# Two-layer modulated trunk with causal attention, state-space mixing and convolutional feed-forward

A Trainium2 kernel in Tile, and a series of changes to it. Each change is traced through the code, then its result is given.

The kernel keeps the activations `x` in SBUF as eight [128, 512] tiles and runs attention, a feed-forward layer, a state-space layer, a second feed-forward layer and a final norm over them. Each large product is three matmuls on the high and low parts that `load_w` and the split copies produce, summed in 2 KiB PSUM banks from `mm` (six) or `aux` (two). Attention is a software pipeline: `window(pr, units)` interleaves scores of pair `pr`, transposes and value products of pair `pr - 1`, and projection units. The queue `bgq` computes modulation columns on the Vector engine in the background, and `ssm_prep` is a generator whose pieces are spread through the first feed-forward layer. The scheduler derives semaphore waits from tile accesses and grants slots at first writes, while `issue_after` and `keep_in_program_order` only shape the issue order.

## The inputs

The reference program's inputs, by name, type and shape:

~~~text
x: float32 [1, 512, 1024]
c: float32 [1, 1024]
norm_mix: float32 [2, 1024]
norm_ffn: float32 [2, 1024]
w_mod: float32 [2, 1024, 6144]
b_mod: float32 [2, 6144]
w_qkv: float32 [1, 1024, 3072]
w_o_attn: float32 [1, 1024, 1024]
w_in_ssm: float32 [1, 1024, 1024]
a_re: float32 [1, 64, 64]
a_im: float32 [1, 64, 64]
log_dt: float32 [1, 64]
b_re: float32 [1, 64, 64, 16]
b_im: float32 [1, 64, 64, 16]
c_re: float32 [1, 64, 16, 64]
c_im: float32 [1, 64, 16, 64]
d_skip: float32 [1, 1024]
w_glu: float32 [1, 1024, 1024]
b_glu: float32 [1, 1024]
w_o_ssm: float32 [1, 1024, 1024]
w_up: float32 [2, 1024, 5632]
conv_w: float32 [2, 3, 5632]
conv_b: float32 [2, 5632]
w_down: float32 [2, 2816, 1024]
norm_out: float32 [1024]
w_fin: float32 [1024, 2048]
b_fin: float32 [2048]
~~~

## The kernel

This version passes the check below. Parts that the changes do not touch are left out, as marked.

~~~python
import math
from contextlib import ExitStack, contextmanager
import concourse.bass as bass
import concourse.tile as tile
from concourse import mybir
F32 = mybir.dt.float32
F32R = mybir.dt.float32r
BF16 = mybir.dt.bfloat16
I32 = mybir.dt.int32
AF = mybir.ActivationFunctionType
ALU = mybir.AluOpType
PSUM = bass.MemoryType.PSUM
DRAM = bass.MemoryType.DRAM
P = 128
T = 512
D = 1024
KD = D // P
F = 2816
NF = F // P
NH = 16
HD = 64
NG = 64
NPAIR = NG // 2
CH = 8
NC = T // CH
EPS = 1e-6
NEG = -1.0e30
NW = 5
MIDK = 3
HEADK = 2
UV = 2
NGLU = 4
NU = 4
NPRE = 2
KPRE = 3
NWT = 4
MIDN = 4
TAIL = 3
_COLS = [("c0", KD), ("norm_mix", 2 * KD), ("norm_ffn", 2 * KD), ("b_mod", 96), ("norm_out", KD),
         ("b_fin", 16), ("b_glu", KD), ("conv_w", 2 * 3 * 2 * NF), ("conv_b", 2 * 2 * NF),
         ("d_skip", KD), ("log_dt", NPAIR), ("a_re", NPAIR), ("a_im", NPAIR)]
_OFF = {}
_n = 0
for _k, _w in _COLS:
    _OFF[_k] = _n
    _n += _w
NSMALL = _n
def trunk(tc, I, out, tap=lambda *a: None):
    with ExitStack() as ctx:
        _trunk(ctx, tc, I, out, tap)
def _trunk(ctx, tc, I, out, tap):
    nc = tc.nc
    V, S, G, PE, SP = nc.vector, nc.scalar, nc.gpsimd, nc.tensor, nc.sync
    def pool(name, bufs=1, **kw):
        return ctx.enter_context(tc.tile_pool(name=name, bufs=bufs, **kw))
    cp = pool("const")
    wp = pool("wp")
    xp = pool("xp")
    hp_ = pool("hp")
    np_ = pool("np")
    mm = pool("mm", 6, space=PSUM)
    aux = pool("aux", 2, space=PSUM)
    dram = pool("dram", space=DRAM)
    def bank(p=None, name="ps"):
        p = p or mm
        return p.tile([P, 512], F32, tag="b", name=name)
    x = [xp.tile([P, T], F32, tag=f"x{k}", name=f"x{k}") for k in range(KD)]
    small = cp.tile([P, NSMALL], F32, tag="small", name="small")
    consts = cp.tile([P, 272], F32, tag="consts", name="consts")
    gctx = ExitStack()
    gvp = gctx.enter_context(tc.tile_pool(name="gemv", bufs=1, side="right"))
    cact = gvp.tile([P, D], F32, tag="cact", name="cact")
    junk = gvp.tile([P, D], BF16, tag="junk", name="junk")
    crow = wp.tile([P, D], F32, tag="wraw", bufs=3, name="crow")[0:1, :]
# ... lines 75 to 82 left out
    ones = cp.tile([P, P], F32, tag="ones", name="ones")
    V.memset(ones, 1.0)
    epst = cp.tile([P, 1], F32, tag="epst", name="epst")
    V.memset(epst, EPS)
    identb = cp.tile([P, P], BF16, tag="identb", name="identb")
    maskb = cp.tile([P, P], BF16, tag="maskb", name="maskb")
    V.tensor_copy(identb, ident)
    V.tensor_copy(maskb, maskf)
    def sm(name, i=0, n=KD):
        o = _OFF[name] + i
        return small[:, o:o + n]
    def load_w(src, n=D, l_eng=None, name="w"):
        raw = wp.tile([P, D], F32, tag="wraw", bufs=3, name=name + "_r")
        wh = wp.tile([P, D], F32R, tag="wH", bufs=NW, name=name + "_h")
        wl = wp.tile([P, D], F32R, tag="wL", bufs=NW, name=name + "_l")
        SP.dma_start(raw[:, :n], src)
        S.activation(wh[:, :n], raw[:, :n], AF.Copy)
        (l_eng or V).tensor_tensor(wl[:, :n], raw[:, :n], wh[:, :n].bitcast(F32), ALU.subtract)
        return wh, wl
    def mm3(ps, lhs, rhs, start, stop, pinned=False):
        (ah, al), (bh, bl) = lhs, rhs
        ins = PE.matmul(ps, ah, bh, start=start, stop=False)
        if pinned:
            tc.keep_in_program_order(ins)
        PE.matmul(ps, ah, bl, start=False, stop=False)
        PE.matmul(ps, al, bh, start=False, stop=stop)
    def wk(w, k):
        return w[0][:, k * P:(k + 1) * P], w[1][:, k * P:(k + 1) * P]
    raw = cp.tile([P, 112], F32, tag="modraw", name="modraw")
    mod = cp.tile([P, 112], F32, tag="mod", name="mod")
    G.memset(raw, 0.0)
    def gemv_step(col, pinned=True, w=None):
        if w is None:
            w = gvp.tile([P, D], F32, tag="wg", bufs=2, name=f"wg{col}")
        SP.dma_start(w, I["w_modT"][col * P:(col + 1) * P, :])
        ins = V.scalar_tensor_tensor(junk, w, 1.0, cact, ALU.mult, ALU.mult, accum_out=raw[:, col:col + 1])
        if pinned:
            tc.keep_in_program_order(ins)
    def gemv_fin(col, n=KD):
        b = sm("b_mod", col, n) if col < 96 else sm("b_fin", col - 96, n)
        V.tensor_tensor(mod[:, col:col + n], raw[:, col:col + n], b, ALU.add)
    def mcol(l, v, j):
        return l * 48 + v * 8 + j
    bgq = []
    for l, v in [(0, 2), (0, 3), (0, 4), (0, 5)] + [(1, v) for v in range(6)] + [(2, 0), (2, 1)]:
        for j in range(KD):
            bgq.append((mcol(l, v, j), None))
        bgq.append((None, mcol(l, v, 0)))
    def bg(n):
        while n > 0 and bgq:
            c, f = bgq.pop(0)
            if c is None:
                gemv_fin(f)
            else:
                gemv_step(c)
                n -= 1
        if bgq and bgq[0][0] is None:
            gemv_fin(bgq.pop(0)[1])
    def scale_of(name, l, base):
        a = cp.tile([P, KD], F32, tag=f"A{name}{l}", name=f"A{name}{l}")
        V.scalar_tensor_tensor(a, mod[:, base:base + KD], 1.0, sm(name, l * KD), ALU.add, ALU.mult)
        return a
    HALF = (slice(0, T // 2), slice(T // 2, T))
    FULL = slice(0, T)
    def new_acc():
        return np_.tile([P, T], F32, tag="acc", bufs=1, name="acc")
    def acc_sq(acc, k, cr=FULL):
        if k == 0:
            S.activation(acc[:, cr], x[0][:, cr], AF.Square)
        else:
            sq = np_.tile([P, T], F32, tag="sq", bufs=2, name="sq")
            S.activation(sq[:, cr], x[k][:, cr], AF.Square)
            V.tensor_tensor(acc[:, cr], acc[:, cr], sq[:, cr], ALU.add)
    def rstd_new(acc):
        return dict(acc=acc, ps=bank(aux, "stat"), dg=np_.tile([P, T], F32, tag="dg", bufs=1, name="dg"), bc={})
    def pe_pin(ins):
        tc.keep_in_program_order(ins)
    def sqrt_table(acc):
        warm = np_.tile([P, 1], F32, tag="warm", bufs=1, name="warm")
        tc.keep_in_program_order(S.activation(warm, acc[:, 0:1], AF.Sqrt, scale=1.0 / D))
    def rstd_stat(R, cr, pinned=False):
        t0, t1 = cr.start // P, cr.stop // P
        ps, dg = R["ps"], R["dg"]
        for i in range(t0, t1):
            ins = PE.matmul(ps[:, i:i + 1], R["acc"][:, i * P:(i + 1) * P], ones[:, 0:1], start=True, stop=True)
            if pinned:
                pe_pin(ins)
        v, sd, y, t = (np_.tile([P, 4], F32, tag=g, bufs=2, name=g)[:, :t1 - t0] for g in ("nv", "nsd", "ny", "ntm"))
        S.activation(sd, ps[:, t0:t1], AF.Sqrt, bias=epst, scale=1.0 / D)
# ... lines 172 to 178 left out
    def rstd_bc(R, cr, pl, pinned=False):
        bc = bank(pl, "rbc")
        ins = PE.matmul(bc[:, cr], ones, R["dg"][:, cr], start=True, stop=True)
        if pinned:
            pe_pin(ins)
        R["bc"][cr.start] = bc
    def new_h():
        hh = [hp_.tile([P, T], F32R, tag=f"hH{k}", name=f"hH{k}") for k in range(KD)]
        hl = [hp_.tile([P, T], F32R, tag=f"hL{k}", name=f"hL{k}") for k in range(KD)]
        return hh, hl
    pin = {}
    def half_cols(ap, cr):
        return ap.rearrange("p (j c) -> p j c", j=CH)[:, :, cr.start // CH:cr.stop // CH]
    def norm_tile(h, k, bc, a, b, cr=FULL, perm=False):
        n = cr.stop - cr.start
        t = np_.tile([P, T], F32, tag="nt1", bufs=2, name="nt1")[:, :n]
        u = np_.tile([P, T], F32, tag="nt2", bufs=1, name="nt2")[:, :n]
# ... lines 196 to 205 left out
        act = S.activation(hh, src, AF.Identity, bias=b[:, k:k + 1], scale=a[:, k:k + 1])
        eng = V if k < UV and cr.start == 0 else G
        pin["pool"] = eng.tensor_scalar(u, src, a[:, k:k + 1], b[:, k:k + 1], ALU.mult, ALU.add)
        dve = V.tensor_tensor(hl, u, hf, ALU.subtract)
        if first:
            pin["head"] = [act, pin["pool"], dve]
    @contextmanager
    def behind_head():
        with ExitStack() as st:
            for ins in pin["head"]:
                st.enter_context(tc.issue_after(ins.ins))
            yield
    def resid(mt, ps, gate, cr, acc2, perm):
        xs, pv = x[mt][:, cr], ps[:, cr]
        if perm:
            xs = xs.rearrange("p (c j) -> p j c", j=CH)
            pv = half_cols(ps, cr)
        V.scalar_tensor_tensor(xs, pv, gate, xs, ALU.mult, ALU.add)
        if acc2 is not None:
            acc_sq(acc2, mt, cr)
    def out_proj(wsrc, rhs, gcol, acc2, nm, tail=TAIL, perm=False, n=D, after=lambda: None, part=()):
        nk = len(rhs)
        whole = KD - (tail if acc2 is not None else 0)
        def cols(ap, cr):
            return half_cols(ap, cr) if perm and cr != FULL else ap[:, cr]
        def run(ps, w, cr, mid=None, k0=0):
            for k in range(k0, nk):
                mk = MIDK if nk > 6 else MIDN
                if mid and k == mk:
                    mid()
                mm3(cols(ps, cr), wk(w, k), (cols(rhs[k][0], cr), cols(rhs[k][1], cr)), k == 0, k == nk - 1, bool(mid) and k == mk)
        def gate(mt):
            return mod[:, gcol + mt:gcol + mt + 1]
        for mt in range(whole):
            if mt < len(part):
                w, ps, k0 = part[mt]
            else:
                w, ps, k0 = load_w(wsrc(mt), n=n, name=f"{nm}{mt}"), bank(name=f"{nm}{mt}"), 0
            run(ps, w, FULL, k0=k0)
            resid(mt, ps, gate(mt), FULL, acc2, perm)
            after()
        ws = [(mt, load_w(wsrc(mt), n=n, name=f"{nm}{mt}"), bank(name=f"{nm}{mt}")) for mt in range(whole, KD)]
        if acc2 is None:
            return None
        sqrt_table(acc2)
        R = rstd_new(acc2)
        ca, cb = HALF
        for mt, w, ps in ws:
            run(ps, w, ca)
            resid(mt, ps, gate(mt), ca, acc2, perm)
        rstd_stat(R, ca)
        for mt, w, ps in ws:
            run(ps, w, cb, mid=(lambda: rstd_bc(R, ca, aux, True)) if mt == KD - 1 else None)
            resid(mt, ps, gate(mt), cb, acc2, perm)
        return R
    def ffn(l, R, prep=None):
# ... lines 262 to 265 left out
        with ExitStack() as fc:
            fp = fc.enter_context(tc.tile_pool(name=f"ffn{l}", bufs=1, reuse_waits="tile"))
            def up_w(i, s):
                r = (l * 2 * NF + 2 * i + s) * P
                return load_w(I["w_up"][r:r + P, :], name=f"up{l}_{i}_{s}", l_eng=G if i < 2 else V), bank(name=f"up{l}_{i}_{s}")
            def conv(i, s, ps):
                mt = s * NF + i
                ca = fp.tile([P, T], F32, tag=f"ca{s}", bufs=2, name=f"ca{s}")
                cw = _OFF["conv_w"] + l * 3 * 2 * NF + mt
                cb = _OFF["conv_b"] + l * 2 * NF + mt
                tapw = [small[:, cw + q * 2 * NF:cw + q * 2 * NF + 1] for q in range(3)]
                S.activation(ca, ps, AF.Identity, bias=small[:, cb:cb + 1], scale=tapw[2])
                V.scalar_tensor_tensor(ca[:, 1:], ps[:, :T - 1], tapw[1], ca[:, 1:], ALU.mult, ALU.add)
                V.scalar_tensor_tensor(ca[:, 2:], ps[:, :T - 2], tapw[0], ca[:, 2:], ALU.mult, ALU.add)
                return ca
            def glu(i, j, cg, cv):
                S.activation(cg, cg, AF.Silu)
                m = fp.tile([P, T], F32, tag="gm", bufs=1, name="gm")
                V.tensor_tensor(m, cg, cv, ALU.mult)
                gh = fp.tile([P, T], F32R, tag=f"gH{j}", name=f"gH{i}")
                gl = fp.tile([P, T], F32R, tag=f"gL{j}", name=f"gL{i}")
                S.activation(gh, m, AF.Copy)
                V.tensor_tensor(gl, m, gh.bitcast(F32), ALU.subtract)
                return gh, gl
            i0 = 0
            step = None
            for gi, gn in enumerate((8, 8, 6)):
                gs = []
                i = i0
                if gi == 0:
                    hd = [(q, s) + up_w(q, s) for q in range(2) for s in range(2)]
                    for cr in HALF:
                        for k in range(KD):
                            if cr.start == 0 and k == 2:
                                rstd_stat(R, HALF[1], True)
                            if cr.start == 0 and k == 6:
                                rstd_bc(R, HALF[1], mm, True)
                            norm_tile(h, k, R["bc"][cr.start], a, b, cr)
                            for _, _, w, ps in hd:
# ... lines 305 to 307 left out
                    i = 2
                    step = prep(fc) if prep else (lambda: None)
                for i in range(i, i0 + gn):
                    av = []
                    for s in range(2):
                        with behind_head() if i < 4 else ExitStack():
                            w, ps = up_w(i, s)
                        for k in range(KD):
                            mm3(ps, wk(w, k), (h[0][k], h[1][k]), k == 0, k == KD - 1)
                        av.append(conv(i, s, ps))
                    gs.append(glu(i, i - i0, *av))
                    bg(3)
                    step()
                def after():
                    bg(1)
                    step()
                R2 = out_proj(lambda mt: I["w_down"][(l * KD + mt) * P:(l * KD + mt + 1) * P, i0 * P:(i0 + gn) * P], gs, mcol(l, 5, 0),
                         acc2 if gi == 2 else None, f"dn{l}_{gi}_", tail=TAIL, n=gn * P, after=after)
                i0 += gn
            while step():
                pass
        return R2
    def attention(acc):
        with ExitStack() as ac:
            ap = ac.enter_context(tc.tile_pool(name="attn", bufs=1, reuse_waits="tile"))
            R = rstd_new(acc)
            rstd_stat(R, FULL)
            rstd_bc(R, FULL, aux)
            psb = R["bc"][0]
            rb = np_.tile([P, T], F32, tag="sq", bufs=2, name="rb")
            S.activation(rb, psb, AF.Copy)
            h = new_h()
            a = cp.tile([P, KD], F32, tag="Amix0", name="Amix0")
            vb = [bank(mm if i < 6 else aux, f"v{i}") for i in range(8)]
            wgs = ap.tile([P, 4, D], F32, tag="vn", name="wgs")
            for k in range(KD):
# ... lines 344 to 347 left out
                V.scalar_tensor_tensor(a[:, k:k + 1], mod[:, mcol(0, 1, k):mcol(0, 1, k) + 1], 1.0, sm("norm_mix", k, 1), ALU.add, ALU.mult)
                norm_tile(h, k, rb if k > 1 else psb, a, mod[:, 0:KD])
                w = load_w(I["w_v"][k * P:(k + 1) * P, :], name=f"wv{k}", l_eng=G)
                for i in range(8):
# ... lines 352 to 354 left out
            vn = ap.tile([P, 4, D], F32, tag="vn", name="vn")
            for i in range(8):
                nb, tt = divmod(i, 4)
                dst = vn[:, tt, nb * 512:(nb + 1) * 512]
                if i % 2:
                    V.tensor_copy(dst, vb[i])
                else:
                    S.activation(dst, vb[i], AF.Copy)
            tap("vn", vn)
# ... lines 364 to 367 left out
            def proj(pr):
                units, r = [], []
                qk[pr] = r
                def unit(s, w, ps, k):
                    mm3(ps, wk(w, k), (h[0][k], h[1][k]), k == 0, k == KD - 1)
                    if k < KD - 1:
                        return
                    if s:
                        th, tl = (ap.tile([P, T], F32R, tag=g, bufs=2, name=f"{g}{pr}") for g in ("kH", "kL"))
                    else:
                        th, tl = (np_.tile([P, T], F32, tag=g, bufs=2, name=f"q_{g}{pr}").bitcast(F32R) for g in ("sq", "nt1"))
                    S.activation(th, ps, AF.Copy)
                    V.tensor_tensor(tl, ps, th.bitcast(F32), ALU.subtract)
                    r.append((th, tl))
                for s, nm in enumerate("qk"):
                    w = load_w(I["w_qk"][(2 * pr + s) * P:(2 * pr + s + 1) * P, :], name=f"w{nm}{pr}", l_eng=G if s else V)
                    ps = bank(name=f"{nm}{pr}")
                    units += [lambda s=s, w=w, ps=ps, k=k: unit(s, w, ps, k) for k in range(KD)]
                return units
            def z_row(pr, i):
                qT, kT = qk[pr]
                if i == 0:
                    wts[pr] = [[None] * 4 for _ in range(2)]
                n = (i + 1) * P
                m = max(n, 2 * P)
                zs = []
                for h2 in range(2):
                    r = slice(h2 * HD, (h2 + 1) * HD)
                    z = bank(aux, f"z{pr}_{i}_{h2}")
                    for qp, kp in ((0, 0), (0, 1), (1, 0)):
                        PE.matmul(z[:, :m], qT[qp][r, i * P:(i + 1) * P], kT[kp][r, :m], start=qp + kp == 0, stop=False)
                    zs.append(z)
                for h2 in range(2):
                    PE.matmul(zs[h2][:, i * P:n], identb, maskb, start=False, stop=True)
                for h2 in range(2):
                    be = ap.tile([P, T], F32, tag="be", bufs=8, name="be")
                    om = ap.tile([P, T + 1], F32, tag="om", bufs=4, name="om")
                    S.activation(be[:, :n], zs[h2][:, :n], AF.Sigmoid, scale=scale)
                    S.activation(om[:, :n], zs[h2][:, :n], AF.Sigmoid, scale=-scale)
                    G.memset(om[:, n:n + 1], 1.0)
                    V.tensor_tensor_scan(om[:, :n][:, ::-1], om[:, :n][:, ::-1], om[:, :n][:, ::-1], 1.0, ALU.mult, ALU.bypass)
                    G.tensor_tensor(be[:, :n], be[:, :n], om[:, 1:n + 1], ALU.mult)
                    wts[pr][h2][i] = be
            wT = {}
            def t_grp(pr, gi):
                js = ((0,), (1,), (2, 3))[gi]
                for h2 in range(2):
                    pt = bank(aux if pr == 7 else mm, name=f"t{pr}_{h2}_{gi}")
                    c = 0
                    for j in js:
                        for i in range(j, 4):
                            PE.transpose(pt[:, c:c + P], wts[pr][h2][i][:, j * P:(j + 1) * P], ident)
                            c += P
                    t = ap.tile([P, T], F32, tag="wT", bufs=NWT, name="wT")
                    if h2:
                        V.tensor_copy(t[:, :c], pt[:, :c])
                    else:
                        S.activation(t[:, :c], pt[:, :c], AF.Copy)
                    wT[pr, h2, gi] = t
            po = {}
            def av(pr, js):
                if 0 in js:
                    po[pr] = bank(name=f"o{pr}")
                for j in js:
                    for h2 in range(2):
                        src = wT[pr, h2, min(j, 2)]
                        src = src[:, 256:384] if j == 3 else src[:, :T - j * P]
                        hd = (2 * pr + h2) * HD
                        PE.matmul(po[pr][h2 * HD:(h2 + 1) * HD, j * P:], vn[:, j, hd:hd + HD], src, start=j == 0, stop=j == 3)
                if 3 in js:
                    o = ap.tile([P, T], F32, tag=f"o{pr}", name=f"oT{pr}")
                    S.activation(o, po[pr], AF.Copy)
                    tap(f"o{pr}", o)
                    oT[pr] = o
            def window(pr, units):
                g = math.ceil(len(units) / 4)
                def fill():
                    for _ in range(min(g, len(units))):
                        units.pop(0)()
                pv = pr - 1
                fill()
                if pv >= 0:
                    t_grp(pv, 0)
                    t_grp(pv, 1)
                if pr < 8:
                    z_row(pr, 0)
                fill()
                if pv >= 0:
                    av(pv, (0, 1))
                    t_grp(pv, 2)
                if pr < 8:
                    z_row(pr, 1)
                fill()
                if pv >= 0:
                    av(pv, (2, 3))
                if pr < 8:
                    z_row(pr, 2)
                fill()
                if pr < 8:
                    z_row(pr, 3)
            for u in proj(0):
                u()
            for pr in range(7):
                window(pr, proj(pr + 1))
                bg(3)
            oh, ol = new_h()
            def split(k):
                S.activation(oh[k], oT[k], AF.Copy)
                V.tensor_tensor(ol[k], oT[k], oh[k].bitcast(F32), ALU.subtract)
            def wsrc(mt):
                return I["w_oa"][mt * P:(mt + 1) * P, :]
            part = [(load_w(wsrc(mt), name=f"wo{mt}"), bank(name=f"wo{mt}")) for mt in range(NPRE)]
            def wo_units(ks):
                return [lambda mt=mt, k=k: mm3(part[mt][1], wk(part[mt][0], k), (oh[k], ol[k]), k == 0, False) for mt in range(NPRE) for k in ks]
            for k in range(6):
                split(k)
            window(7, wo_units(range(KPRE)))
            bg(3)
            split(6)
            window(8, wo_units(range(KPRE, 7)))
            split(7)
            acc2 = new_acc()
            R = out_proj(wsrc, list(zip(oh, ol)), mcol(0, 2, 0), acc2, "wo", part=[(w, ps, 7) for w, ps in part])
        return R
    sB = dram.tile([8, P, 2, 512], F32, tag="sB", name="sB")
    sC = dram.tile([8, P, 2, 4 * 144], F32, tag="sC", name="sC")
    sT = dram.tile([8, P, 8, P], F32, tag="sT", name="sT")
    sR = dram.tile([8, P, 4, 256], F32, tag="sR", name="sR")
    def ssm_prep(fc):
        pp = fc.enter_context(tc.tile_pool(name="prep", bufs=1, reuse_waits="tile"))
        E = G
        def v32(tag, n=NPAIR, dt=F32, bufs=1):
            return pp.tile([P, n], dt, tag=tag, bufs=bufs, name=tag)
        def expo(dst, src, tg):
            xx, k, r, p = (v32(f"e{q}") for q in range(4))
            ki = v32("eki", dt=I32)
            MAGIC = 12582912.0
            V.tensor_scalar(xx, src, -87.0, 88.0, ALU.max, ALU.min)
            V.tensor_scalar(k, xx, 1.4426950408889634, MAGIC, ALU.mult, ALU.add)
            V.tensor_scalar(k, k, MAGIC, None, ALU.subtract)
            V.scalar_tensor_tensor(r, k, -0.693145751953125, xx, ALU.mult, ALU.add)
            V.scalar_tensor_tensor(r, k, -1.4286068203094173e-06, r, ALU.mult, ALU.add)
            cs = [1 / 5040, 1 / 720, 1 / 120, 1 / 24, 1 / 6, 0.5, 1.0]
# ... lines 511 to 516 left out
        def gen():
# ... lines 518 to 527 left out
            MAGIC = 12582912.0
# ... lines 529 to 539 left out
            def cmul(orr, oi, ar, ai, br, bi, t1, t2, e=E):
                e.tensor_tensor(t1, ar, br, ALU.mult)
                e.tensor_tensor(t2, ai, bi, ALU.mult)
                e.tensor_tensor(orr, t1, t2, ALU.subtract)
                e.tensor_tensor(t1, ar, bi, ALU.mult)
                e.tensor_tensor(t2, ai, br, ALU.mult)
                e.tensor_tensor(oi, t1, t2, ALU.add)
            pw = pp.tile([P, 2, 9, NPAIR], F32, tag="pw", name="pw")
# ... lines 548 to 554 left out
            er = pp.tile([P, 6, 2, NPAIR], F32, tag="er", name="er")
            def sq(d, sr, si_):
                cmul(d[:, 0, :], d[:, 1, :], sr, si_, sr, si_, tmp, tmp2)
# ... lines 558 to 582 left out
            pt_ = tc1.enter_context(tc.tile_pool(name="prept", bufs=1, reuse_waits="tile"))
            HP = NPAIR // 2
            for hb in range(2):
                ps_ = slice(hb * HP, (hb + 1) * HP)
                tb = pt_.tile([P, 2, HP, NC], F32, tag="tb", name="tb")
                tt = pt_.tile([P, 2, HP, 32], F32, tag="tt", name="tt")
# ... lines 589 to 596 left out
                def put(slot, ap):
                    SP.dma_start(sR[hb * 4:(hb + 1) * 4, :, slot, :].rearrange("b p n -> p b n"), ap.rearrange("p (b q) c -> p b (q c)", b=4))
                put(0, tb[:, 0])
                put(1, tb[:, 1])
                ns = pt_.tile([P, HP, NC], F32, tag="rho", name="ns")
                E.tensor_scalar(ns, tb[:, 1], -1.0, 0.0, ALU.mult, ALU.add)
                put(2, ns)
                rho = pt_.tile([P, HP, NC], F32, tag="rho", name="rho")
# ... lines 605 to 610 left out
            pb = tc2.enter_context(tc.tile_pool(name="prepb", bufs=1, reuse_waits="tile"))
            kza = pb.tile([P, 2, 112 + P], F32, tag="kz", name="kz")
            E.memset(kza[:, :, :112], 0.0)
            pwb = pp.tile([P, 2, NPAIR, 8], F32, tag="pwb", name="pwb")
# ... lines 615 to 617 left out
            for bi in range(8):
                qs = slice(bi * 4, bi * 4 + 4)
                bc = pb.tile([P, 4, 4, 16], F32, tag="bc", bufs=1, name="bc")
                for q, nm in enumerate(("b_re", "b_im", "c_re", "c_im")):
                    SP.dma_start(bc[:, q, :, :].rearrange("p a b -> p (a b)"), I[nm][:, bi * 64:(bi + 1) * 64])
                def br(ap, n):
                    return ap.rearrange("p (q o) -> p q o", o=1).to_broadcast([P, 4, n])
                bb = pb.tile([P, 2, 4, 16], F32, tag="bb", bufs=2, name="bb")
                t1 = pb.tile([P, 4 * 144], F32, tag="t1", name="t1")
                t2 = pb.tile([P, 4 * 144], F32, tag="t2", name="t2")
                def v3(t, n):
                    return t[:, :4 * n].rearrange("p (q o) -> p q o", q=4)
                cmul(bb[:, 0], bb[:, 1], bc[:, 0], bc[:, 1], br(fr[:, qs], 16), br(fi[:, qs], 16), v3(t1, 16), v3(t2, 16))
                bl = pb.tile([P, 2, 4, 8, 16], F32, tag="bl", name="bl")
                cl = pb.tile([P, 2, 4, 9, 16], F32, tag="cl", name="cl")
                def v4(t, a):
                    return t[:, :4 * a * 16].rearrange("p (q a h) -> p q a h", q=4, a=a)
                def pv(ri):
                    return pwb[:, ri, qs, :].rearrange("p q (a o) -> p q a o", o=1).to_broadcast([P, 4, 8, 16])
                def bv(ri):
                    return bb[:, ri].rearrange("p q (o h) -> p q o h", o=1).to_broadcast([P, 4, 8, 16])
                cmul(bl[:, 0], bl[:, 1], bv(0), bv(1), pv(0), pv(1), v4(t1, 8), v4(t2, 8))
                yield
                def cpv(ri):
                    v = pw[:, ri, :, qs].rearrange("p a q -> p q a")
                    return v.rearrange("p q (a o) -> p q a o", o=1).to_broadcast([P, 4, 9, 16])
                def cv(ri):
                    return bc[:, 2 + ri].rearrange("p q (o h) -> p q o h", o=1).to_broadcast([P, 4, 9, 16])
# ... lines 646 to 654 left out
                bt = pb.tile([P, 2, 512], F32, tag="bt", name="bt")
                for ri in range(2):
                    pt = bank(aux, f"pt{bi}_{ri}")
                    for q in range(4):
                        PE.transpose(pt[:, q * P:(q + 1) * P], bl[:, ri, q].rearrange("p a h -> p (a h)"), ident)
                    S.activation(bt[:, ri, :], pt, AF.Copy)
                SP.dma_start(sB[bi].rearrange("p r n -> p (r n)"), bt.rearrange("p r n -> p (r n)"))
                yield
                bd = pb.tile([P, 2, 4, 32], F32, tag="bd", name="bd")
                E.memset(bd, 0.0)
                for g2 in range(2):
                    rr = slice(g2 * 64, g2 * 64 + 64)
                    E.tensor_copy(bd[rr, :, :, g2 * 16:g2 * 16 + 16], bb[rr])
                pk = bank(aux, f"pk{bi}")
                for ri in range(2):
                    for q in range(4):
                        PE.matmul(pk[q * 32:(q + 1) * 32, :P], bd[:, ri, q, :], cl[:, ri, q, 0:8, :].rearrange("p a h -> p (a h)"), start=ri == 0, stop=ri == 1)
                kz = kza[:, bi % 2, :]
                S.activation(kz[:, 112:], pk[:, :P], AF.Copy)
                V.scalar_tensor_tensor(kz[:, 112:128], delta, sm("d_skip", bi, 1), kz[:, 112:128], ALU.mult, ALU.add)
                for j in range(8):
                    r0 = j * 16
                    SP.dma_start(sT[bi, r0:r0 + 16, :, :].rearrange("h g c -> g h c"), kz[:, 112 - 16 * j:240 - 16 * j])
                yield
            tc2.close()
        g = gen()
        def step():
            try:
                with behind_head(), tc.issue_after(pin["pool"].ins):
                    next(g)
                return True
            except StopIteration:
                return False
        return step
    sU = dram.tile([8, CH, P, NC], F32, tag="sU", name="sU")
    def ssm(R):
        b = mod[:, mcol(1, 0, 0):mcol(1, 0, 0) + KD]
        a = scale_of("norm_mix", 1, mcol(1, 1, 0))
        h = new_h()
        with ExitStack() as zc:
            zp = zc.enter_context(tc.tile_pool(name="ssz", bufs=1, reuse_waits="tile"))
            zf = [zp.tile([P, T], F32, tag=f"z{k}", name=f"z{k}") for k in range(KD)]
            with ExitStack() as sc:
                sp = sc.enter_context(tc.tile_pool(name="ssm", bufs=1, reuse_waits="tile"))
                blk = [dict() for _ in range(8)]
                dense = []
                owed = [0.0, 0.0]
                def tick(cost):
                    owed[0] += cost
                    if dense and owed[0] >= owed[1]:
                        owed[0] -= owed[1]
                        dense.pop(0)()
                def st_load(bi):
                    d = blk[bi]
                    d["B"] = sp.tile([P, 2, 512], F32, tag="pB", bufs=2, name="pB")
                    d["R"] = sp.tile([P, 4, 256], F32, tag="pR", bufs=2, name="pR")
                    d["T"] = sp.tile([P, 8, P], F32, tag="pT", bufs=2, name="pT")
                    d["C"] = sp.tile([P, 2, 4, 144], F32, tag="pC", bufs=2, name="pC")
                    SP.dma_start(d["B"].rearrange("p r n -> p (r n)"), sB[bi].rearrange("p r n -> p (r n)"))
                    SP.dma_start(d["R"].rearrange("p r n -> p (r n)"), sR[bi].rearrange("p r n -> p (r n)"))
                    SP.dma_start(d["T"].rearrange("p r n -> p (r n)"), sT[bi].rearrange("p r n -> p (r n)"))
                    SP.dma_start(d["C"].rearrange("p r q n -> p (r q n)"), sC[bi].rearrange("p r n -> p (r n)"))
                def u_out(bi, ps):
                    d = blk[bi]
                    ut = sp.tile([P, T], F32, tag="ut", bufs=2, name="ut")
                    S.activation(ut, ps, AF.Copy)
                    SP.dma_start(sU[bi].rearrange("j p c -> p j c"), ut.rearrange("p (j c) -> p j c", j=CH))
                    u = d["u"] = sp.tile([P, 8, NC], F32, tag="u", bufs=NU, name="u")
                    SP.dma_start(u.rearrange("p g c -> p (g c)"), sU[bi].rearrange("j (h g) c -> (j h) (g c)", g=8))
                def st_scan(bi):
                    d = blk[bi]
                    u = d["u"]
                    pv = bank(aux, name=f"pv{bi}")
                    for q in range(4):
                        for ri in range(2):
                            for g2 in range(2):
                                PE.matmul(pv[g2 * 64:g2 * 64 + 64, ri * 256 + q * 64:ri * 256 + q * 64 + 64],
                                          d["B"][:, ri, q * P + g2 * 64:q * P + g2 * 64 + 64], u[:, 2 * q + g2, :], start=True, stop=True)
                                tick(0.07)
                    R = d["R"]
                    v2 = pv.rearrange("p (r n) -> p r n", r=2)
                    cosb = R[:, 0:1, :].to_broadcast([P, 2, 256])
                    def tmp(tag):
                        return sp.tile([P, 2, 256], F32, tag=tag, name=tag)
# ... lines 739 to 747 left out
                    st = d["st"] = sp.tile([P, 2, 4, NC], F32, tag="st", bufs=2, name="st")
# ... lines 749 to 752 left out
                def st_out(bi):
                    d = blk[bi]
                    u, st = d["u"], d["st"]
                    py = bank(aux, name=f"py{bi}")
                    for q in range(4):
                        for g2 in range(2):
# ... lines 759 to 767 left out
                    yn = d["yn"] = sp.tile([P, 8, 4, 16], F32, tag="yn", bufs=2, name="yn")
                    S.activation(yn.rearrange("p i q h -> p q i h"), py.rearrange("p (q i h) -> p q i h", q=4, i=8), AF.Copy)
                def st_tr(bi):
                    yn = blk[bi]["yn"]
                    pz = bank(aux, f"pz{bi}")
                    for i in range(8):
                        for g2 in range(2):
                            rr = slice(g2 * 64, g2 * 64 + 64)
                            PE.matmul(pz[rr, i * NC:(i + 1) * NC], yn[rr, i].rearrange("p q h -> p (q h)"), ident[rr, g2 * 64:g2 * 64 + 64], start=True, stop=True)
                            tick(0.07)
                    S.activation(zf[bi], pz, AF.Gelu_apprx_tanh)
                    tap(f"z{bi}", zf[bi])
                def u_w(bi):
                    return load_w(I["w_in"][bi * P:(bi + 1) * P, :], name=f"win{bi}", l_eng=G)
                def stage(s_, n_dense):
                    cost = 1.12 * (s_ < 8) + 2.9 * (0 <= s_ - 1 < 8) + 1.12 * (0 <= s_ - 2 < 8)
                    owed[0], owed[1] = 0.0, cost / max(1, n_dense)
                    if s_ < 8:
                        st_scan(s_)
                    if 0 <= s_ - 1 < 8:
                        st_out(s_ - 1)
                    if s_ + 1 < 8:
                        st_load(s_ + 1)
                    if 0 <= s_ - 2 < 8:
                        st_tr(s_ - 2)
                    flush()
                def flush():
                    while dense:
                        dense.pop(0)()
                st_load(0)
                hd = [(u_w(bi), bank(name=f"u{bi}")) for bi in range(4)]
                for cr in HALF:
                    for k in range(KD):
                        if cr.start == 0 and k == 2:
                            rstd_stat(R, HALF[1], True)
                        if cr.start == 0 and k == 6:
                            rstd_bc(R, HALF[1], mm, True)
                        norm_tile(h, k, R["bc"][cr.start], a, b, cr, perm=True)
                        for w, ps in hd:
# ... lines 807 to 809 left out
                def u_units(bi):
                    with behind_head():
                        w = u_w(bi)
                    ps = bank(name=f"u{bi}")
                    def unit(k):
                        mm3(ps, wk(w, k), (h[0][k], h[1][k]), k == 0, k == KD - 1)
                        if k == KD - 1:
                            u_out(bi, ps)
                    dense.extend(lambda k=k: unit(k) for k in range(KD))
# ... lines 819 to 823 left out
                zh = new_h()
                gb = [bank(name=f"glu{mt}") for mt in range(NGLU)]
                def glu_units(k):
                    w = load_w(I["w_gluk"][k * P:(k + 1) * P, :], n=NGLU * P, name=f"wglk{k}", l_eng=G)
                    S.activation(zh[0][k], zf[k], AF.Copy)
                    V.tensor_tensor(zh[1][k], zf[k], zh[0][k].bitcast(F32), ALU.subtract)
                    dense.extend(lambda mt=mt: mm3(gb[mt], wk(w, mt), (zh[0][k], zh[1][k]), k == 0, k == KD - 1) for mt in range(NGLU))
# ... lines 831 to 833 left out
            gp = zc.enter_context(tc.tile_pool(name="ssg", bufs=1, reuse_waits="tile"))
            gz = []
            for mt in range(KD):
                if mt < NGLU:
                    ps = gb[mt]
                else:
                    w = load_w(I["w_glu"][(mt - NGLU) * P:(mt - NGLU + 1) * P, :], name=f"wgl{mt}")
                    ps = bank(name=f"glu{mt}")
                    for k in range(KD):
                        mm3(ps, wk(w, k), (zh[0][k], zh[1][k]), k == 0, k == KD - 1)
                sg = gp.tile([P, T], F32, tag="sg", bufs=2, name="sgl")
                S.activation(sg, ps, AF.Sigmoid, bias=sm("b_glu", mt, 1))
                V.tensor_tensor(sg, sg, zf[mt], ALU.mult)
                gh = gp.tile([P, T], F32R, tag=f"gzH{mt}", name=f"gzH{mt}")
                gl = gp.tile([P, T], F32R, tag=f"gzL{mt}", name=f"gzL{mt}")
# ... lines 849 to 852 left out
            R = out_proj(lambda mt: I["w_os"][mt * P:(mt + 1) * P, :], gz, mcol(1, 2, 0), acc2, "wos", perm=True)
        return R
    acc = new_acc()
    pc = [bank(name=f"pc{q}") for q in range(2)]
    for q in range(2):
        PE.matmul(pc[q], ones[0:1, :], crow[:, q * 512:(q + 1) * 512], start=True, stop=True)
# ... lines 859 to 861 left out
    R = attention(acc)
    for k in range(KD):
        tap(f"x1_{k}", x[k])
    R = ffn(0, R, prep=ssm_prep)
    for k in range(KD):
        tap(f"x2_{k}", x[k])
    bg(1000)
    gctx.close()
    R = ssm(R)
    for k in range(KD):
        tap(f"x3_{k}", x[k])
    R = ffn(1, R)
    a = scale_of("norm_out", 0, mcol(2, 1, 0))
    b = mod[:, mcol(2, 0, 0):mcol(2, 0, 0) + KD]
    with tc.tile_pool(name="fin", bufs=1, reuse_waits="tile") as op:
        rstd_stat(R, HALF[1])
        rstd_bc(R, HALF[1], mm)
        for cr in HALF:
            for k in range(KD):
                t = op.tile([P, T // 2], F32, tag="t", bufs=4, name="ft")
                o = op.tile([P, T // 2], F32, tag="o", bufs=16, name="fo")
                V.tensor_tensor(t, x[k][:, cr], R["bc"][cr.start][:, cr], ALU.mult)
                if k % 2:
                    G.tensor_scalar(o, t, a[:, k:k + 1], b[:, k:k + 1], ALU.mult, ALU.add)
                else:
                    S.activation(o, t, AF.Identity, bias=b[:, k:k + 1], scale=a[:, k:k + 1])
                SP.dma_start(out[k * P:(k + 1) * P, cr], o)
def _layout(i):
    import numpy as np
    def pack(w):
        k, m = w.shape
        return w.reshape(k // P, P, m // P, P).transpose(2, 1, 0, 3).reshape(m, k)
    def vec(v):
        return v.reshape(-1, P).T
    def pairs(v):
        return v.reshape(NPAIR, 2 * 64).T
    def pairs16(v):
        return v.reshape(NPAIR, P, 16).transpose(1, 0, 2).reshape(P, NPAIR * 16)
# ... lines 900 to 946 left out
def kernel(**inputs):
# ... lines 948 to 952 left out
    aps = {k: nc.dram_tensor(f"in_{k}_dram", arrays[f"in_{k}_dram"].shape, F32, kind="ExternalInput").ap()
           for k in (n[3:-5] for n in arrays)}
    out = nc.dram_tensor("out_0_dram", (D, T), F32, kind="ExternalOutput").ap()
    with tile.TileContext(nc, schedule_with_timeline_sim=True) as tc:
        trunk(tc, aps, out)
    r = run_bass_kernel_spmd(nc, [arrays], core_ids=[0])
# ... lines 959 to 961 left out
~~~

## The check

Each version is built for the chip and then run in the instruction-level simulator with its race detector on. The run must end, and the outputs must be finite and agree with the reference within bounds. A version can fail by a data race (a PSUM bank conflict among them), a semaphore race, a deadlock, NaN or inf, wrong values, a read of memory that it has not written, or a refusal by the build. The simulator fills memory that was never written with NaN and refuses most reads of bytes that still belong to an earlier tile. Tile gives a tile its slot at its first write; tiles of one tag take their slots in the order in which the code first writes them, while other ready work may be reordered; a deadlock over slots is found when the kernel is built.

## Change 1, to the kernel above

~~~diff
--- before.py
+++ after.py
@@ -412,7 +412,7 @@
             def t_grp(pr, gi):
                 js = ((0,), (1,), (2, 3))[gi]
                 for h2 in range(2):
-                    pt = bank(aux if pr == 7 else mm, name=f"t{pr}_{h2}_{gi}")
+                    pt = bank(name=f"t{pr}_{h2}_{gi}")
                     c = 0
                     for j in js:
                         for i in range(j, 4):
@@ -481,10 +481,9 @@
                 return [lambda mt=mt, k=k: mm3(part[mt][1], wk(part[mt][0], k), (oh[k], ol[k]), k == 0, False) for mt in range(NPRE) for k in ks]
             for k in range(6):
                 split(k)
-            window(7, wo_units(range(KPRE)))
-            bg(3)
+            window(7, wo_units(range(6)))
             split(6)
-            window(8, wo_units(range(KPRE, 7)))
+            window(8, wo_units((6,)))
             split(7)
             acc2 = new_acc()
             R = out_proj(wsrc, list(zip(oh, ol)), mcol(0, 2, 0), acc2, "wo", part=[(w, ps, 7) for w, ps in part])
@@ -680,7 +679,7 @@
         g = gen()
         def step():
             try:
-                with behind_head(), tc.issue_after(pin["pool"].ins):
+                with tc.issue_after(pin["pool"].ins):
                     next(g)
                 return True
             except StopIteration:
~~~

The change takes every `t_grp` bank from `mm`, puts `wo_units` for k 0 to 5 into `window(7, ...)`, drops the `bg(3)` after it, and removes `behind_head()` from `step`. Two things are to be checked: whether `gemv_fin` writes all `mod` columns that `ffn(0, ...)` reads before they are read, and whether `window(8, ...)` always finds a free `mm` bank for `t_grp` and `po[7]`.

`bgq` begins with vectors (0, 2), (0, 3), (0, 4), (0, 5), each eight columns followed by one `gemv_fin`. That call is what writes their part of `mod`; `G.memset(raw, 0.0)` fills `raw` only. Ahead of `ffn(0, R, prep=ssm_prep)` the calls left are `bg(3)` in `for pr in range(7):`, so 21 columns: 8 + 8 + 5. Vectors 2 and 3 are finished. Three columns of vector 4 and its `gemv_fin`, for `mod[:, 32:40]`, stay queued.

Attention uses vectors 0 to 2 and the gate of `ffn` uses `mcol(l, 5, 0)`; 3 and 4 feed the `a` and `b` of its `norm_tile(h, k, R["bc"][cr.start], a, b, cr)`. Those calls precede the first `bg(3)` in `ffn`, so columns 32 to 39 are read with no earlier writer to wait for.

In `window(8, ...)`, two `part` banks and four transpose tiles fill six `mm` banks. Pair 6 has released all four `wT` slots, so the copies free banks for `po[7]` and the third group. The banks hold; the norm of `ffn(0, ...)` takes unwritten `mod` bytes.

Verdict: it reads memory that it has not written, or goes out of bounds.

Result: the version read memory that it had not written, or went out of bounds.

~~~text
RuntimeError: Attempt to read data for sbuf tensor mod_114 (id: 24) accessed memory that's uninitialized
~~~

## Change 2, to the kernel above

~~~diff
--- before.py
+++ after.py
@@ -481,10 +481,10 @@
                 return [lambda mt=mt, k=k: mm3(part[mt][1], wk(part[mt][0], k), (oh[k], ol[k]), k == 0, False) for mt in range(NPRE) for k in ks]
             for k in range(6):
                 split(k)
-            window(7, wo_units(range(KPRE)))
+            window(7, wo_units(range(6)))
             bg(3)
             split(6)
-            window(8, wo_units(range(KPRE, 7)))
+            window(8, wo_units((6,)))
             split(7)
             acc2 = new_acc()
             R = out_proj(wsrc, list(zip(oh, ol)), mcol(0, 2, 0), acc2, "wo", part=[(w, ps, 7) for w, ps in part])
~~~

The change runs the `wo_units` for k 0 to 5 in `window(7, ...)` and leaves only k 6 for `window(8, ...)`. Two things are to be checked: whether `oh[k]` and `ol[k]` are written by `split` before each unit that reads them, and whether each `part` bank accumulates every k once, starting with k 0, until `out_proj` resumes at k 7.

`window(6, ...)` runs `av(5, (2, 3))`, so `oT[0]` to `oT[5]` exist when `for k in range(6):` calls `split(k)`. `oT[6]` is set by `av(6, (2, 3))` inside `window(7, ...)`, and `split(6)` follows that window. The units in `window(7, ...)` read `oh[k]` and `ol[k]` for k 0 to 5; the only later units, in `window(8, ...)`, read k 6. Each read is therefore traced after its write by `S` and `V`, and the matmul waits for both.

With `NPRE = 2`, `wo_units(range(6))` yields 12 units and `g` is 3, so four fills run all 12: k 0 to 5 of `wo0`, then of `wo1`. `wo_units((6,))` yields two, run by the first two fills of `window(8, ...)`. Only `k == 0` passes `start`; the Trainium skill's page "PSUM — Partial Sum Buffer" says such a matmul clears the `has_written` bits, not the data, of its whole 2 KiB bank, and each `part` tile is one bank. `run(ps, w, FULL, k0=k0)` starts at 7 and stops there, so each bank sums k 0 to 7 once.

Verdict: it passes the check.

Result: the version passed the check.

## Change 3, on top of change 2

~~~diff
--- before.py
+++ after.py
@@ -31,8 +31,7 @@
 UV = 2
 NGLU = 4
 NU = 4
-NPRE = 2
-KPRE = 3
+NPRE = 4
 NWT = 4
 MIDN = 4
 TAIL = 3
@@ -412,7 +411,7 @@
             def t_grp(pr, gi):
                 js = ((0,), (1,), (2, 3))[gi]
                 for h2 in range(2):
-                    pt = bank(aux if pr == 7 else mm, name=f"t{pr}_{h2}_{gi}")
+                    pt = bank(name=f"t{pr}_{h2}_{gi}")
                     c = 0
                     for j in js:
                         for i in range(j, 4):
~~~

The change raises `NPRE` to 4, deletes `KPRE`, and takes every `t_grp` bank from `mm`. Two things are to be checked: whether six `mm` banks suffice in `window(8, ...)` for four `part` banks, `po[7]` and the `t_grp` banks, and whether the `wH`, `wL` and `wraw` slots let `out_proj` load its remaining weights while four preloaded ones are held.

`KPRE` has no use left in the version it starts from. `wo_units(range(6))` now gives 24 units with `g` 6, so each fill of `window(7, ...)` opens one `part` bank, and four of six `mm` banks are held in `window(8, ...)`. First writes there run `t_grp(7, 0)`, `t_grp(7, 1)`, `po[7]`, `t_grp(7, 2)`. The first four transpose tiles pass through two banks, since their copies find the four `wT` slots that `av(6, ...)` released. `po[7]` then takes one bank, `av(7, (0, 1))` reads and frees all four `wT` tiles, and the last two transpose tiles use the other bank in turn. Two banks suffice.

Of five `wH` and five `wL` slots, `wo0` to `wo3` hold four and `wo4` takes the fifth. `wo5` to `wo7` can sit in the three `wraw` slots until `wo0`, `wo1` and `wo2` finish. Those finish at k 7 in `run(ps, w, FULL, k0=k0)`, which needs `oh[7]`, `ol[7]` and their own banks, and no later weight. The slots turn over in code order.

Verdict: it passes the check.

Result: the version passed the check.

## Change 4, on top of change 3

~~~diff
--- before.py
+++ after.py
@@ -452,8 +452,8 @@
                     z_row(pr, 0)
                 fill()
                 if pv >= 0:
+                    t_grp(pv, 2)
                     av(pv, (0, 1))
-                    t_grp(pv, 2)
                 if pr < 8:
                     z_row(pr, 1)
                 fill()
@@ -679,7 +679,7 @@
         g = gen()
         def step():
             try:
-                with behind_head(), tc.issue_after(pin["pool"].ins):
+                with tc.issue_after(pin["pool"].ins):
                     next(g)
                 return True
             except StopIteration:
~~~

The change moves `t_grp(pv, 2)` ahead of `av(pv, (0, 1))` in `window` and removes `behind_head()` from `step`. Two things are to be checked: whether the instructions of `ssm_prep` on `V` and `S` keep their data and slot dependencies without those edges, and whether `po[7]` can get an `mm` bank while the third group's copies wait for `wT` slots that `av` frees.

`behind_head()` enters `issue_after`, whose edges order issue and carry no semaphore wait. `S.activation(bt[:, ri, :], pt, AF.Copy)` still waits for the transposes into `pt`, and a rewritten `bt` still waits for its DMA to `sB`. Data and slot dependencies in `ssm_prep` stay.

In `window(8, ...)` four `part` banks are held, leaving two of the six in `mm`. `t_grp(7, 0)` and `t_grp(7, 1)` pass through these two, and their copies fill all four `wT` slots. `t_grp(7, 2)` now comes next in first-write order: its two transpose tiles take both banks, and their copies need `wT` slots.

Those slots are freed by `av(7, (0, 1))`, the only reader of the four held tiles. Its first matmul is the first write of `po[7]`, which needs an `mm` bank: four are `part`, two hold the third group. The third group cannot be copied without `wT`. The `part` banks stay open until k 7, which reads `oh[7]` from `split(7)`, from `oT[7]`, from `po[7]`. The circle closes, and no slot in it can be granted.

Verdict: it deadlocks.

Result: the version deadlocked.

~~~text
DeadlockException: Deadlock detected!
Tile up0_0_0_r_2789 (needed by I-2792, InstDMACopy from kernel.py::97) is waiting for a slot of tag 'wraw' of pool 'wp' (bufs=3); all of that tag's slots are held by wo5_r_2557, wo6_r_2564, wo7_r_2571.
Tile wo5_h_2558 (needed by I-2561, InstActivation from kernel.py::98) is waiting for a slot of tag 'wH' of pool 'wp' (bufs=5); all of that tag's slots are held by wo0_h_2164, wo1_h_2171, wo2_h_2178, wo3_h_2185, wo4_h_2523.
Tile wT_2468 (needed by I-2469, InstActivation from kernel.py::424) is waiting for a slot of tag 'wT' (without tag= or offset=, a tile's tag is its name) of pool 'attn' (bufs=4); all of that tag's slots are held by wT_2440, wT_2447, wT_2453, wT_2459.
[cut]
~~~

## Change 5, on top of change 2

~~~diff
--- before.py
+++ after.py
@@ -412,7 +412,7 @@
             def t_grp(pr, gi):
                 js = ((0,), (1,), (2, 3))[gi]
                 for h2 in range(2):
-                    pt = bank(aux if pr == 7 else mm, name=f"t{pr}_{h2}_{gi}")
+                    pt = bank(name=f"t{pr}_{h2}_{gi}")
                     c = 0
                     for j in js:
                         for i in range(j, 4):
@@ -680,7 +680,7 @@
         g = gen()
         def step():
             try:
-                with behind_head(), tc.issue_after(pin["pool"].ins):
+                with tc.issue_after(pin["pool"].ins):
                     next(g)
                 return True
             except StopIteration:
~~~

The change takes every `t_grp` bank from `mm`, that of pair 7 included, and removes `behind_head()` from `step`. Two things are to be checked: whether `mm` can serve two `part` banks, `po[7]` and the `t_grp` banks in `window(8, ...)` in first-write order, and whether `ssm_prep` work on `V` and `S` remains ordered by its tile dependencies when it may issue before `pin["head"]`.

`window(7, ...)` opens `wo0` in its first fill and `wo1` in its third, so two of six `mm` banks are held in `window(8, ...)`. First writes there are four transpose tiles from `t_grp(7, 0)` and `t_grp(7, 1)`, then `po[7]`, then two from `t_grp(7, 2)`. Two plus four is six. `av(6, (2, 3))` has read the last `wT` tiles of pair 6, so the four copies get the four slots and release their banks. `po[7]` takes one, and the third group takes two, five in all; its copies get the `wT` slots that `av(7, (0, 1))` frees with `po[7]` already granted. Every bank is granted in order.

In `ssm_prep`, `cmul` writes `bl` on `G`, `PE.transpose` reads it into `pt`, `S.activation(bt[:, ri, :], pt, AF.Copy)` reads `pt`, and SP stores `bt`. `V.scalar_tensor_tensor(kz[:, 112:128], ...)` follows the `S` write of the same `kz`. Each pair shares a tile, from which its wait is generated. `behind_head()` added issue-order edges only, so an earlier issue leaves these waits intact.

Verdict: it passes the check.

Result: the version passed the check.
